# A change to a kernel

A Trainium2 kernel in Tile. Each change is traced through the code before it is run; then its result is given, and at the end why.

## The inputs

From the reference program:

~~~python
D_MODEL = 1024
BATCH = 1
SEQ = 256
DEPTH = 2
HEAD_DIM = 64
ROPE_THETA = 10000.0
GRID_W = 64
Q_BLOCK = 128
EPS = 1e-6
NEG_INF = -1e30
DA_HEADS = 4
GQ_HEADS = 8
GQ_KV = 2
DIL_GROUPS = ((128, 1), (512, 4), (2048, 16))
DIL_HEADS = 8
WIN_BLOCK = 64
NA_HEADS = 8
NA_ROWS = 8
NA_COLS = 16
NA_QC = 16
NA_KC_BLK = NA_QC + NA_COLS
N_BRANCH = 4
BRANCH_W = 512
D_FF = 2816
CONV_W = 3
A_QK = DA_HEADS * 2 * HEAD_DIM
A_V = DA_HEADS * 2 * HEAD_DIM
B_Q = GQ_HEADS * HEAD_DIM
B_KV = GQ_KV * HEAD_DIM
C_QKV = len(DIL_GROUPS) * DIL_HEADS * HEAD_DIM
D_QKV = NA_HEADS * HEAD_DIM
GATE_W = N_BRANCH * D_MODEL
PART_SIZES = (A_QK, A_QK, A_V, B_Q, B_KV, B_KV, C_QKV, C_QKV, C_QKV, D_QKV, D_QKV, D_QKV, GATE_W)
N_IN = sum(PART_SIZES)
kernel_name = 'hybrid_gated_mixer_encoder'
_drawn_inputs = setup_inputs
def setup_inputs(seed: int = 0) -> dict:
    key = jax.random.key(seed)
    ks = jax.random.split(key, 16)
    def nrm(k, shape, scale):
        return jax.random.normal(k, shape, jnp.float32) * scale
    return {
        'x': nrm(ks[0], (BATCH, SEQ, D_MODEL), 1.0),
        'norm1_g': 1.0 + nrm(ks[1], (DEPTH, D_MODEL), 0.02),
        'w_in': nrm(ks[2], (DEPTH, D_MODEL, N_IN), D_MODEL ** -0.5),
        'qk_g': 1.0 + nrm(ks[3], (DEPTH, N_BRANCH, 2, HEAD_DIM), 0.02),
        'lam': nrm(ks[4], (DEPTH, 4, HEAD_DIM), 0.1),
        'subln_g': 1.0 + nrm(ks[5], (DEPTH, 2 * HEAD_DIM), 0.02),
        'rpb': nrm(ks[6], (DEPTH, NA_HEADS, 2 * NA_ROWS - 1, 2 * NA_COLS - 1), 0.1),
        'w_branch': nrm(ks[7], (DEPTH, N_BRANCH, BRANCH_W, D_MODEL), BRANCH_W ** -0.5),
        'w_out': nrm(ks[8], (DEPTH, D_MODEL, D_MODEL), D_MODEL ** -0.5),
        'norm2_g': 1.0 + nrm(ks[9], (DEPTH, D_MODEL), 0.02),
        'w_up': nrm(ks[10], (DEPTH, D_MODEL, 2 * D_FF), D_MODEL ** -0.5),
        'conv_w': nrm(ks[11], (DEPTH, CONV_W, 2 * D_FF), CONV_W ** -0.5),
        'conv_b': nrm(ks[12], (DEPTH, 2 * D_FF), 0.02),
        'w_down': nrm(ks[13], (DEPTH, D_FF, D_MODEL), D_FF ** -0.5),
    }
def setup_inputs(seed=0):
    import zlib
    import numpy as np
    out = dict(_drawn_inputs(seed))
    spreads = {}
    factors = {'qk_g': 3.715, 'subln_g': 4.483, 'rpb': 4.034, 'norm2_g': 2.8, 'conv_b': 2.818}
    for name, (base, spread) in spreads.items():
        noise = np.random.default_rng([zlib.crc32(name.encode()), seed]).standard_normal(out[name].shape)
        drawn = base * np.exp(spread * noise) if base else spread * noise
        out[name] = jnp.asarray(drawn.astype(out[name].dtype))
    for name, factor in factors.items():
        out[name] = (out[name] * factor).astype(out[name].dtype)
    return out
~~~

## The kernel

This version passes the check below.

~~~python
import math
from contextlib import ExitStack
import numpy as np
import concourse.bass as bass
import concourse.tile as tile
from concourse import mybir
from concourse.masks import make_identity
F32 = mybir.dt.float32
F32R = mybir.dt.float32r
AF = mybir.ActivationFunctionType
ALU = mybir.AluOpType
AX = mybir.AxisListType
DM = 1024
S = 256
DEPTH = 2
HD = 64
DFF = 2816
N_IN = 12544
EPS = 1e-6
BIG = 1e30
AQ, AK, AV, BQ, BKV, CQ, CK, CV, DQ, DK, DV, GATES = (
    0, 512, 1024, 1536, 2048, 2304, 3840, 5376, 6912, 7424, 7936, 8448)
MA, MB, MC, MD = range(4)
LOAD_AHEAD = 3
def constants():
    i = np.arange(256)
    tok = 64 * (i % 4) + 4 * (i // 4 % 16) + i // 64
    tile_tok = tok.reshape(2, 128).T
    def angles(pos, dim):
        inv = np.float32(10000.0) ** (-(np.arange(0, dim, 2, dtype=np.float32) / np.float32(dim)))
        return (pos.astype(np.float32)[..., None] * inv.astype(np.float32)).astype(np.float32)
    def half_split(a):
        c, s = np.cos(a), np.sin(a)
        return np.concatenate([c, c], -1), np.concatenate([-s, s], -1)
    rope = np.zeros((128, 2, 2, 2, 64), np.float32)
    rope[:, 0, 0], rope[:, 0, 1] = half_split(angles(tile_tok, 64))
    cr, sr = half_split(angles(tile_tok // 64, 32))
    cc, sc = half_split(angles(tile_tok % 64, 32))
    rope[:, 1, 0] = np.concatenate([cr, cc], -1)
    rope[:, 1, 1] = np.concatenate([sr, sc], -1)
    p = np.arange(128)
    cb = 2 * np.arange(2)[None] + p[:, None] // 64
    c = 16 * cb + p[:, None] // 4 % 4 * 4 + p[:, None] // 16 % 4
    kc = np.clip(16 * cb - 8, 0, 32)[..., None] + np.arange(32)
    start = np.clip(c - 8, 0, 48)[..., None]
    maskd = np.where((kc >= start) & (kc < start + 16), 0.0, BIG).astype(np.float32)
    maskc = np.zeros((128, 2, 384), np.float32)
    cls = p // 4 % 4
    same = np.where(cls[:, None] == cls[None, :64], 0.0, BIG)
    for a in range(2):
        maskc[:, a, :256] = np.where(np.abs(tile_tok[:, a][:, None] - tok[None]) <= 64, 0.0, BIG)
        maskc[:64, a, 320:] = same[:64]
        maskc[64:, a, 256:320] = same[64:]
    perm = np.zeros((128, 128), np.float32)
    perm[64 * (p // 64) + 16 * (3 - p % 4) + 15 - (4 * (p // 4 % 4) + p // 16 % 4), p] = 1.0
    return np.concatenate([rope.reshape(128, -1), maskd.reshape(128, -1), perm], 1), maskc
def half(a, t):
    return a[..., t * 128:(t + 1) * 128]
def four(p):
    return p.rearrange("p (k n) -> p k n", k=4)
class Trunk:
    def __init__(self, tc, ctx, d):
        self.tc, self.nc, self.d = tc, tc.nc, d
        pool = lambda name, bufs, **kw: ctx.enter_context(tc.tile_pool(name=name, bufs=bufs, **kw))
        self.cp = pool("consts", 1)
        self.wp = pool("weights", 5)
        self.ap = pool("acts", 1)
        self.tp = pool("temps", 2)
        self.pp = pool("psum", 1, space=bass.MemoryType.PSUM)
        self.n = 0
        self.pairs = set()
        self.hold = {}
        self.late = set()
        self.jobs = []
        self.sched = {}
    def name(self, s):
        self.n += 1
        return f"{s}_{self.n}"
    def sb(self, pool, tag, shape, dt=F32, bufs=None):
        kw = {} if bufs is None else {"bufs": bufs}
        return pool.tile(shape, dt, tag=tag, name=self.name(tag), **kw)
    def t4(self, shape, dt=F32):
        return self.sb(self.ap, "t4", shape, dt, bufs=14)
    def ps(self, tag, shape=(128, 512)):
        bufs = {"mm": 4, "s": 1, "tp": 2, "o": 1}[tag]
        return self.pp.tile(list(shape), F32, tag=tag, name=self.name(tag), bufs=bufs)
    def small(self, tag, cols, bufs=4):
        return self.sb(self.tp, "sm_" + tag, [128, cols], F32, bufs=bufs)
    def setup(self):
        nc, d = self.nc, self.d
        self.x = self.cp.tile([128, 2, DM], F32, tag="x", name="x")
        self.ident = self.cp.tile([128, 128], F32, tag="ident", name="ident")
        make_identity(nc, self.ident)
        self.mhalf = self.cp.tile([128, 8], F32, tag="mhalf", name="mhalf")
        nc.gpsimd.memset(self.mhalf, -0.5)
        self.cst = self.cp.tile([128, 704], F32, tag="cst", name="cst")
        self.maskc = self.cp.tile([128, 2, 384], F32, tag="maskc", name="maskc")
        self.rope = self.cst[:, :512].rearrange("p (m c t d) -> p m c t d", m=2, c=2, t=2)
        self.maskd = self.cst[:, 512:576].rearrange("p (t k) -> p t k", t=2)
        self.perm = self.cst[:, 576:]
        self.hTh = self.cp.tile([128, 8, S], F32R, tag="hTh", name="hTh")
        self.hTl = self.cp.tile([128, 8, S], F32R, tag="hTl", name="hTl")
        self.tab = self.cp.tile([128, 3, 2, 2, 2, 64], F32, tag="tab", name="tab")
        self.dtab = self.cp.tile([128, 64], F32, tag="dtab", name="dtab")
        self.cwT = self.cp.tile([128, 4, 44], F32, tag="cwT", name="cwT")
    def late_setup(self):
        nc, d = self.nc, self.d
        nc.sync.dma_start(self.cst, d["cst"])
        nc.sync.dma_start(self.maskc, d["maskc"])
    def dram(self, name, offset, ap):
        t = self.d[name]
        return bass.AP(t.tensor, offset, ap)
    def rows(self, name, u, c0, n):
        return self.dram(name, u * DM + c0, [[4 * DM, 16], [64 * DM, 4], [1, n]])
    def load_g(self, l, which):
        g = self.sb(self.cp, "gbc", [128, DM], F32, bufs=1)
        self.nc.sync.dma_start(g, self.dram(which, l * DM, [[0, 128], [1, DM]]))
        return g
    def rsqrt_mean(self, dst, ss, n):
        nc = self.nc
        nc.gpsimd.tensor_scalar(dst, ss, EPS, None, op0=ALU.add)
        nc.gpsimd.tensor_tensor(dst, dst, self.mhalf[:, :n], ALU.pow)
    def prologue(self, l):
        nc = self.nc
        qkg = self.sb(self.cp, "qkg", [128, 4, 2, 64], F32, bufs=1)
        nc.sync.dma_start(qkg, self.dram("qk_g", l * 512, [[0, 128], [1, 512]]))
        lam = self.sb(self.cp, "lam", [128, 4, 64], F32, bufs=1)
        nc.sync.dma_start(lam, self.dram("lam", l * 256, [[0, 128], [1, 256]]))
        self.sg = self.sb(self.cp, "sg", [128, 1], F32, bufs=2)
        nc.sync.dma_start(self.sg, self.dram("subln_g", l * 128, [[1, 128], [1, 1]]))
        self.lambda_init = 0.8 - 0.6 * math.exp(-0.3 * l)
        for m in (MB, MA, MC):
            for k in range(2):
                f = 1.0
                if k == 0:
                    f = -0.125 if m == MC else 0.125
                g = qkg[:, m, k, :]
                for t in range(2):
                    nc.vector.scalar_tensor_tensor(
                        self.tab[:, m, k, 0, t, :], self.rope[:, m % 2, 0, t, :], f, g, op0=ALU.mult, op1=ALU.mult)
                    w = 16 if m == MB else 32
                    v = lambda a: a.rearrange("p (a b w) -> p a b w", b=2, w=w)
                    for b in range(2):
                        nc.vector.scalar_tensor_tensor(
                            v(self.tab[:, m, k, 1, t, :])[:, :, b, :], v(self.rope[:, m % 2, 1, t, :])[:, :, b, :], f,
                            v(g)[:, :, 1 - b, :], op0=ALU.mult, op1=ALU.mult)
        nc.vector.scalar_tensor_tensor(self.dtab, qkg[:, MD, 0, :], -0.125, qkg[:, MD, 1, :], op0=ALU.mult, op1=ALU.mult)
        pr = self.sb(self.tp, "lamp", [128, 2, 64], F32, bufs=1)
        lv = lam.rearrange("p (a b) d -> p a b d", b=2)
        nc.vector.tensor_tensor(pr, lv[:, :, 0, :], lv[:, :, 1, :], ALU.mult)
        s2 = self.small("lam", 2, 2)
        nc.vector.tensor_reduce(s2, pr, AX.X, ALU.add)
        nc.scalar.activation(s2, s2, AF.Exp)
        self.neglam = self.sb(self.cp, "neglam", [128, 1], F32, bufs=2)
        nc.vector.tensor_tensor(self.neglam, s2[:, 1:2], s2[:, 0:1], ALU.subtract)
        nc.vector.tensor_scalar(self.neglam, self.neglam, -self.lambda_init, None, op0=ALU.add)
        nc.vector.tensor_scalar(self.sg, self.sg, 1.0 - self.lambda_init, None, op0=ALU.mult)
    def bias_loads(self, l):
        self.braw = []
        for t in range(2):
            raw = self.t4([128, 8, 125])
            for s in range(2):
                cb = 2 * t + s
                off = l * 3720 + 124 + min(max(16 * cb - 8, 0), 32) - 16 * cb
                for r in range(4):
                    self.nc.sync.dma_start(raw[64 * s + 16 * r:64 * s + 16 * r + 16],
                                           self.dram("rpb", off + 31 * r, [[1, 16], [465, 8], [1, 125]]))
            self.braw.append(raw)
    def neigh_bias(self, slots=None):
        self.G = self.sb(self.ap, "G", [128, 4096], F32, bufs=1)
        self.dbias = self.G[:, :2048].rearrange("p (t h k) -> p t h k", t=2, h=8)
        for i in range(4):
            t, h = i // 2, 4 * (i % 2)
            p = self.ps(("s", "tp", "tp", "o")[i])
            self.nc.tensor.matmul(p[:, :500], self.perm, self.braw[t][:, h:h + 4, :], start=True, stop=True)
            if slots is None:
                self.bias_out(p, t, h)
            else:
                self.at(slots + i, 2, lambda p=p, t=t, h=h: self.bias_out(p, t, h, (self.last_split,)))
    def bias_out(self, p, t, h, after=None):
        base, mb = p[:], self.maskd[:, t, :]
        mk = bass.AP(mb.tensor, mb.offset, [mb.ap[0], (0, 4), (4, 8), (1, 4)])
        for j in range(4):
            rows = bass.AP(base.tensor, base.offset + 125 * j, [base.ap[0], (31, 4), (4, 8), (1, 4)])
            out = self.dbias[:, t, h + j, :].rearrange("p (u c r) -> p r c u", u=4, c=8)
            with self.behind(after):
                self.nc.vector.tensor_tensor(out, mk, rows, ALU.subtract)
    def conv_params(self, l):
        nc = self.nc
        raw = self.t4([44, 4, 128])
        nc.sync.dma_start(raw[:, 0:3, :], self.dram("conv_w", l * 3 * 2 * DFF, [[128, 44], [2 * DFF, 3], [1, 128]]))
        nc.sync.dma_start(raw[:, 3, :], self.dram("conv_b", l * 2 * DFF, [[128, 44], [1, 128]]))
        self.cwraw = raw
    def conv_transpose(self):
        p = self.ps("tp")
        for j in range(4):
            self.nc.tensor.transpose(p[:, j * 44:(j + 1) * 44], self.cwraw[:, j, :], self.ident[:44, :44])
        self.nc.vector.tensor_copy(self.cwT, p[:, :176].rearrange("p (j c) -> p j c", j=4))
    def add_jobs(self, *jobs):
        self.jobs.extend(jobs)
    def load(self, j):
        if j >= len(self.jobs):
            return
        job = self.jobs[j]
        job["w"] = self.sb(self.wp, "w", [128, 2048], F32, bufs=3)
        for dst, src in job["src"](job["w"][:]):
            self.nc.sync.dma_start(dst, src)
    def split(self, i):
        j, c = divmod(i, 2)
        if j >= len(self.jobs):
            return
        job = self.jobs[j]
        hi = self.sb(self.wp, "hi", [128, 1024], F32R, bufs=5)
        lo = self.sb(self.wp, "lo", [128, 1024], F32R, bufs=5)
        w = job["w"][:, c * 1024:(c + 1) * 1024]
        self.nc.scalar.copy(hi, w)
        self.last_split = self.nc.vector.tensor_tensor(lo, w, hi[:].bitcast(F32), ALU.subtract).ins
        job.setdefault("hl", []).append((hi, lo))
    def at(self, j, q, fn):
        self.sched.setdefault((j, q), []).append(fn)
    def fat(self, s, fn):
        j = math.floor(s)
        self.at(j, int((s - j) * 4), fn)
    def run(self):
        for j in range(1, LOAD_AHEAD):
            self.load(j)
        for i in range(3):
            self.split(i)
        for j, job in enumerate(self.jobs):
            first, second = j in self.pairs, j - 1 in self.pairs
            self.load(j + LOAD_AHEAD)
            if not second:
                self.split(2 * j + 3)
            for fn in self.sched.get((j, -1), []):
                fn()
            for q in range(4):
                src, sq = job, q
                if first:
                    src, sq = self.jobs[j + q // 2], q % 2
                elif second:
                    src, sq = self.jobs[j - 1 + q // 2], 2 + q % 2
                src["mm"](src["hl"], sq)
                if q == 1 and j not in self.late:
                    with self.behind(self.hold.get((j, 0))):
                        self.split(2 * j + (3 if second else 4))
                for fn in self.sched.get((j, q), []):
                    fn()
            if second:
                with self.behind(self.hold.get((j, 1))):
                    if j in self.late:
                        self.split(2 * j + 3)
                    self.split(2 * j + 4)
    def behind(self, last):
        stack = ExitStack()
        for i in last or ():
            stack.enter_context(self.tc.issue_after(i))
        return stack
    def mm3(self, out, xh, xl, wh, wl, first, last, stationary_w=False):
        mm = self.nc.tensor.matmul
        if stationary_w:
            mm(out, wh, xh, start=first, stop=False)
            mm(out, wl, xh, start=False, stop=False)
            mm(out, wh, xl, start=False, stop=last)
        else:
            mm(out, xh, wh, start=first, stop=False)
            mm(out, xh, wl, start=False, stop=False)
            mm(out, xl, wh, start=False, stop=last)
    def tok_block(self, src, xs, kt0, nkt, tot, out, cols, tile_major=False, local=False):
        steps = [(k, t) for k in range(nkt) for t in range(2)]
        if tile_major:
            steps = [(k, t) for t in range(2) for k in range(nkt)]
        per = len(steps) // 4
        nh = nkt // 2
        def mm(hl, q):
            xh, xl = xs()
            o = out()
            hv, lv = ([hl[h][i].rearrange("p (k n) -> p k n", k=nh) for h in range(len(hl))] for i in range(2))
            todo = steps[q * per:(q + 1) * per]
            if tile_major and isinstance(o[1], tuple) and q >= 2:
                todo = [(k, 1) for k in range(nkt)]
            for k, t in todo:
                kt = kt0 + k
                kx = k if local else kt
                h, lo = hv[k // nh], lv[k // nh]
                parts = [(o[t], 0, cols)] if not isinstance(o[t], tuple) else [(o[t][i], i * cols // 2, cols // 2) for i in range(2)]
                if tile_major and len(parts) == 2:
                    parts = [parts[q - 2]]
                for p, c0, cn in parts:
                    self.mm3(p[:, :cn], half(xh[:, kx, :], t), half(xl[:, kx, :], t), h[:, k % nh, c0:c0 + cn], lo[:, k % nh, c0:c0 + cn], kt == 0, kt == tot - 1)
        return {"src": src, "mm": mm}
    def wsrc(self, name, base, ld, row0, nkt, col0, cols):
        def src(w):
            return [(w.rearrange("p (k n) -> p k n", k=nkt),
                     self.dram(name, base + row0 * ld + col0, [[ld, 128], [128 * ld, nkt], [1, cols]]))]
        return src
    def in_block(self, l, col0, tile_major=False):
        cell = {}
        def out():
            if "o" not in cell:
                cell["o"] = [self.ps("mm"), self.ps("mm")]
            return cell["o"]
        xs = lambda: (self.hTh, self.hTl)
        for h in range(2):
            self.add_jobs(self.tok_block(self.wsrc("w_in", l * DM * N_IN, N_IN, h * 512, 4, col0, 512),
                                         xs, h * 4, 4, 8, out, 512, tile_major=tile_major))
        return cell
    def norm_vec(self, t, g, ss, n):
        nc = self.nc
        rs = self.small("nr", 1)
        nc.vector.tensor_scalar(rs, ss[:, 0:1], ss[:, 1:2], EPS, op0=ALU.add, op1=ALU.add)
        if n == 3:
            nc.vector.tensor_tensor(rs, rs, ss[:, 2:3], ALU.add)
        nc.gpsimd.tensor_tensor(rs, rs, self.mhalf[:, :1], ALU.pow)
        xn = self.t4([128, DM])
        for i in range(2):
            s = slice(i * 512, (i + 1) * 512)
            nc.vector.scalar_tensor_tensor(xn[:, s], self.x[:, t, s], rs[:, 0:1], g[i] if isinstance(g, list) else g[:, s], op0=ALU.mult, op1=ALU.mult)
        return xn
    def norm_tr(self, t, xn, by_token=False):
        for i in range(2):
            p = self.ps("mm")
            for k in range(4):
                self.nc.tensor.transpose(p[:, k * 128:(k + 1) * 128], xn[:, i * 512 + k * 128:i * 512 + (k + 1) * 128], self.ident)
            hl = [a[:, i * 4:i * 4 + 4, :] for a in (self.hTh, self.hTl)]
            if not by_token:
                last = self.evac_split([(four(p), *(half(a, t) for a in hl))])
                continue
            pv = p.rearrange("p (k u c r) -> p u k c r", k=4, u=2, c=16)
            tv = [a.rearrange("p k (r c u) -> p u k c r", r=4, c=16) for a in hl]
            last = self.evac_split([(pv[:, u], tv[0][:, 2 * t + u], tv[1][:, 2 * t + u]) for u in range(2)])
        return last
    def evac_split(self, parts, scale=None):
        nc = self.nc
        for p, h, lo in parts:
            i0 = nc.scalar.copy(h, p) if scale is None else nc.scalar.activation(h, p, AF.Copy, scale=scale)
        for p, h, lo in parts:
            if scale is None:
                i1 = nc.vector.tensor_tensor(lo, p, h.bitcast(F32), ALU.subtract)
            else:
                i1 = nc.vector.scalar_tensor_tensor(lo, p, scale, h.bitcast(F32), op0=ALU.mult, op1=ALU.subtract)
        return i0.ins, i1.ins
    def sumsq(self, t, cols, ss, i):
        junk = self.sb(self.tp, "sq", [128, 512], F32, bufs=1)
        self.nc.scalar.activation(junk[:, :cols.stop - cols.start], self.x[:, t, cols], AF.Square, scale=1.0 / 32.0,
                                  accum_out=ss[:, i:i + 1])
    def qk_vec(self, p, t, m, k, nh, res):
        nc = self.nc
        w = nh * 64
        sq = self.sb(self.tp, "sq", [128, 512], F32, bufs=1)
        nc.scalar.activation(sq[:, :w], p[:, :w], AF.Square, scale=0.125)
        rs = self.small("qr", 8)
        hv = lambda a: a.rearrange("p (h d) -> p h d", d=64)
        nc.vector.tensor_reduce(rs[:, :nh], hv(sq[:, :w]), AX.X, ALU.add)
        self.rsqrt_mean(rs[:, :nh], rs[:, :nh], nh)
        qn = self.sb(self.tp, "qn", [128, 512], F32, bufs=3)
        nc.vector.tensor_tensor(hv(qn[:, :w]), hv(p[:, :w]), rs[:, :nh].unsqueeze(2).to_broadcast([128, nh, 64]), ALU.mult)
        if m == MD:
            if k == 1:
                nc.vector.tensor_tensor(hv(qn[:, :w]), hv(qn[:, :w]),
                                        self.dtab.unsqueeze(1).to_broadcast([128, nh, 64]), ALU.mult)
        else:
            t2 = self.sb(self.tp, "t2", [128, 512], F32, bufs=1)
            hw = 16 if m == MB else 32
            rv = lambda a: a.rearrange("p (h b w) -> p h b w", b=2, w=hw)
            tv = lambda a: a.rearrange("p (a b w) -> p a b w", b=2, w=hw)
            na = 64 // (2 * hw)
            for a in range(na):
                for b in range(2):
                    o = t2[:, :w].rearrange("p (h a b w) -> p h a b w", a=na, b=2, w=hw)[:, :, a, b, :]
                    i = qn[:, :w].rearrange("p (h a b w) -> p h a b w", a=na, b=2, w=hw)[:, :, a, 1 - b, :]
                    sv = tv(self.tab[:, m, k, 1, t, :])[:, a, b, :]
                    nc.vector.tensor_tensor(o, i, sv.unsqueeze(1).to_broadcast([128, nh, hw]), ALU.mult)
            nc.vector.tensor_tensor(hv(qn[:, :w]), hv(qn[:, :w]),
                                    self.tab[:, m, k, 0, t, :].unsqueeze(1).to_broadcast([128, nh, 64]), ALU.mult)
            nc.vector.tensor_tensor(qn[:, :w], qn[:, :w], t2[:, :w], ALU.add)
        res[t] = qn
    def qk_transpose(self, res, t, dst, m, k):
        nc = self.nc
        qn = res[t]
        p = self.ps("tp")
        if m == MB and k == 1:
            dup = self.sb(self.tp, "t2", [128, 512], F32, bufs=1)
            src = qn[:, :128].rearrange("p (g d) -> p g d", g=2).unsqueeze(2).to_broadcast([128, 2, 2, 64])
            nc.vector.tensor_copy(dup[:, :256].rearrange("p (g r d) -> p g r d", g=2, r=2), src)
            for i in range(2):
                nc.tensor.transpose(p[:, i * 128:(i + 1) * 128], dup[:, i * 128:(i + 1) * 128], self.ident)
            nc.scalar.copy(dst[:, :2, t * 128:(t + 1) * 128], p[:, :256].rearrange("p (k n) -> p k n", k=2))
            return
        for i in range(4):
            nc.tensor.transpose(p[:, i * 128:(i + 1) * 128], qn[:, i * 128:(i + 1) * 128], self.ident)
        if m == MD and k == 0:
            src = p.rearrange("p (k u c j) -> p u k c j", k=4, u=2, c=4)
            out = dst.rearrange("p k (c u j) -> p u k c j", c=4, u=4)
            for u in range(2):
                nc.scalar.copy(out[:, 2 * t + u], src[:, u])
            return
        nc.scalar.copy(dst[:, :, t * 128:(t + 1) * 128], p.rearrange("p (k n) -> p k n", k=4))
    def unit(self, u):
        return {"S": lambda: self.score(u), "T": lambda: self.transp(u), "V": lambda: self.pv(u)}
    def score(self, u):
        nc = self.nc
        m, t = u["m"], u["t"]
        st = u["st"]
        p = self.ps("s")
        e = self.sb(self.tp, "e", [128, 512], F32, bufs=3)
        u["e"] = e
        if "sums" not in st:
            st["sums"] = {}
        if t not in st["sums"]:
            st["sums"][t] = self.small("sums", 8)
        sums = st["sums"][t]
        ts_ = slice(t * 128, (t + 1) * 128)
        if m == MC:
            h = u["h"]
            pr, r = h // 2, slice(64 * (h % 2), 64 * (h % 2) + 64)
            nc.tensor.matmul(p[:, :256], st["qT"][0][r, pr, ts_], st["kT"][0][r, pr, :], start=True, stop=True)
            for b in range(2):
                bs = slice(t * 128 + 64 * b, t * 128 + 64 * b + 64)
                for g in (1, 2):
                    c0 = 256 + 64 * ((g - 1) if b == 0 else (2 - g))
                    nc.tensor.matmul(p[64 * b:64 * b + 64, c0:c0 + 64], st["qT"][g][r, pr, bs], st["kT"][g][r, pr, bs], start=True, stop=True)
            mn = self.small("mn", 4)
            nc.vector.tensor_tensor_reduce(e[:, :384], p[:, :384], self.maskc[:, t, :], 1.0, 3e38, ALU.add, ALU.min, mn[:, 0:1])
            nc.scalar.activation(e[:, :384], e[:, :384], AF.Exp, scale=-1.0, bias=mn[:, 0:1], accum_out=sums[:, h:h + 1])
            return
        if m == MD:
            mn = self.small("mn", 4)
            heads = [2 * i + u["k"] for i in range(4)]
            r = slice(64 * u["k"], 64 * u["k"] + 64)
            for i, h in enumerate(heads):
                kv = st["kT"][0][r, h // 2, :].rearrange("p (u x) -> p u x", u=4)
                for s in range(2):
                    cb = 2 * t + s
                    c0 = min(max(16 * cb - 8, 0), 32)
                    nc.tensor.matmul(p[64 * s:64 * s + 64, i * 128:(i + 1) * 128], st["qT"][0][r, h // 2, 64 * cb:64 * cb + 64],
                                     kv[:, :, c0:c0 + 32], start=True, stop=True)
            for i, h in enumerate(heads):
                s = slice(i * 128, (i + 1) * 128)
                nc.vector.tensor_tensor_reduce(e[:, s], p[:, s], self.dbias[:, t, h, :], 1.0, 3e38, ALU.add, ALU.min, mn[:, i:i + 1])
                nc.scalar.activation(e[:, s], e[:, s], AF.Exp, scale=-1.0, bias=mn[:, i:i + 1], accum_out=sums[:, h:h + 1])
            return
        k = u["k"]
        h0 = 4 * (k // 2) + k % 2
        heads = (h0, h0 + 2)
        r = slice(64 * (h0 % 2), 64 * (h0 % 2) + 64)
        for i, h in enumerate(heads):
            kp = h // 4 if m == MB else h // 2
            nc.tensor.matmul(p[:, i * 256:(i + 1) * 256], st["qT"][0][r, h // 2, ts_], st["kT"][0][r, kp, :], start=True, stop=True)
        mn = self.small("mn", 4)
        nc.vector.tensor_reduce(mn[:, :2], p.rearrange("p (c k) -> p c k", c=2), AX.X, ALU.max, negate=True)
        for i, h in enumerate(heads):
            s = slice(i * 256, (i + 1) * 256)
            nc.scalar.activation(e[:, s], p[:, s], AF.Exp, bias=mn[:, i:i + 1], accum_out=sums[:, h:h + 1])
        if m == MA and k % 2 == 1:
            cf = self.small("cf", 4)
            sv = sums[:, h0 - 1:h0 + 3].rearrange("p (h c) -> p h c", c=2)
            nc.vector.reciprocal(cf[:, 0:2], sv[:, :, 1])
            nc.vector.scalar_tensor_tensor(cf[:, 2:4], sv[:, :, 0], self.neglam_l[u["l"]][:, 0:1], cf[:, 0:2], op0=ALU.mult, op1=ALU.mult)
            e0 = st["prev"]
            for i in range(2):
                s = slice(i * 256, (i + 1) * 256)
                nc.vector.scalar_tensor_tensor(e[:, s], e[:, s], cf[:, 2 + i:3 + i], e0[:, s], op0=ALU.mult, op1=ALU.add)
        st["prev"] = e
    def transp(self, u):
        nc = self.nc
        if u["m"] == MA and u["k"] % 2 == 0:
            return
        n = 3 if u["m"] == MC else 4
        p = self.ps("tp")
        e = u["e"]
        for i in range(n):
            nc.tensor.transpose(p[:, i * 128:(i + 1) * 128], e[:, i * 128:(i + 1) * 128], self.ident)
        pt = self.sb(self.tp, "pt", [128, 512], F32, bufs=2)
        nc.vector.tensor_copy(pt[:, :n * 128], p[:, :n * 128])
        u["pt"] = pt
    def pv(self, u):
        nc = self.nc
        if u["m"] == MA and u["k"] % 2 == 0:
            return
        m, t, st, pt = u["m"], u["t"], u["st"], u["pt"]
        o = st.setdefault("o", {})
        if t not in o:
            o[t] = self.ps("o")
        o = o[t]
        v = st["v"]
        blk = lambda i: pt[:, i * 128:(i + 1) * 128]
        if m == MC:
            h = u["h"]
            s = slice(h * 64, (h + 1) * 64)
            for i in range(2):
                nc.tensor.matmul(o[:, s], blk(i), v[0][:, i, s], start=i == 0, stop=False)
            for b in range(2):
                nc.tensor.matmul(o[64 * b:64 * b + 64, s], blk(2)[:, 64 * b:64 * b + 64], v[1 + b][:, t, s], start=False, stop=True)
        elif m == MD:
            for i in range(4):
                h = 2 * i + u["k"]
                hs = slice(h * 64, (h + 1) * 64)
                for s in range(2):
                    nc.tensor.matmul(o[64 * s:64 * s + 64, hs], blk(i)[:, 64 * s:64 * s + 64], v[1 + t][:, s, hs], start=True, stop=True)
        elif m == MA:
            for c in range(2):
                h = u["k"] - 1 + c
                s = slice(h * 128, (h + 1) * 128)
                for i in range(2):
                    nc.tensor.matmul(o[:, s], blk(2 * c + i), v[0][:, i, s], start=i == 0, stop=i == 1)
        else:
            for c in range(2):
                h = 4 * (u["k"] // 2) + u["k"] % 2 + 2 * c
                s = slice(h * 64, (h + 1) * 64)
                vs = slice((h // 4) * 64, (h // 4) * 64 + 64) if m == MB else s
                for i in range(2):
                    nc.tensor.matmul(o[:, s], blk(2 * c + i), v[0][:, i, vs], start=i == 0, stop=i == 1)
        if u["last"]:
            self.finish(u, o)
    def finish(self, u, o):
        nc = self.nc
        m, t, st = u["m"], u["t"], u["st"]
        sums = st["sums"][t]
        nh = 4 if m == MA else 8
        d = 512 // nh
        hv = lambda a: a.rearrange("p (h d) -> p h d", d=d)
        if "osb" not in st:
            st["osb"] = self.t4([128, 2, 512])
        osb = st["osb"]
        r = self.small("rcp", 8)
        if m == MA:
            nc.vector.reciprocal(r[:, :4], sums.rearrange("p (h c) -> p h c", c=2)[:, :, 0])
            sq = self.sb(self.tp, "sq", [128, 512], F32, bufs=1)
            nc.vector.tensor_tensor(hv(osb[:, t, :]), hv(o[:]), r[:, :4].unsqueeze(2).to_broadcast([128, 4, 128]), ALU.mult)
            nc.scalar.activation(sq, osb[:, t, :], AF.Square, scale=1.0 / math.sqrt(128.0))
            rr = self.small("rr", 4)
            nc.vector.tensor_reduce(rr, hv(sq[:]), AX.X, ALU.add)
            self.rsqrt_mean(rr[:, :4], rr[:, :4], 4)
            nc.vector.tensor_tensor(hv(osb[:, t, :]), hv(osb[:, t, :]), rr.unsqueeze(2).to_broadcast([128, 4, 128]), ALU.mult)
        else:
            nc.vector.reciprocal(r, sums)
            nc.vector.tensor_tensor(hv(osb[:, t, :]), hv(o[:]), r.unsqueeze(2).to_broadcast([128, 8, 64]), ALU.mult)
    def o_transpose(self, st, m, t):
        nc = self.nc
        if "oTh" not in st:
            st["oTh"] = self.t4([128, 4, S], F32R)
            st["oTl"] = self.t4([128, 4, S], F32R)
        p = self.ps("tp")
        for i in range(4):
            nc.tensor.transpose(p[:, i * 128:(i + 1) * 128], st["osb"][:, t, i * 128:(i + 1) * 128], self.ident)
        oh, ol = st["oTh"][:], st["oTl"][:]
        if m == MD:
            pv = p.rearrange("p (k s u j) -> p s k u j", k=4, s=2, u=4)
            v = lambda a: a.rearrange("p k (u t s j) -> p t s k u j", u=4, t=2, s=2)[:, t]
            self.evac_split([(pv[:, s], v(oh)[:, s], v(ol)[:, s]) for s in range(2)])
        else:
            self.evac_split([(four(p), half(oh, t), half(ol, t))], scale=st["scale"][:, 0:1] if m == MA else None)
    def layer(self, l):
        nc = self.nc
        base = len(self.jobs)
        J = lambda s: base + s
        if not hasattr(self, "neglam_l"):
            self.neglam_l, self.sg_l = {}, {}
        def start():
            if l == 0:
                self.late_setup()
                self.bias_loads(0)
            self.prologue(l)
            if l == 0:
                self.neigh_bias()
            self.neglam_l[l] = self.neglam
            self.sg_l[l] = self.sg
        stt = [{"qT": [], "kT": [], "v": []} for _ in range(4)]
        slot = [0]
        def qk(m, k, col0, tile_major=False):
            cell = self.in_block(l, col0, tile_major)
            slot[0] += 2
            e = slot[0] - 1
            res = {}
            c2 = {}
            def vec(t):
                self.qk_vec(cell["o"][t], t, m, k, 8, res)
            def tr(t):
                if "d" not in c2:
                    c2["d"] = self.t4([128, 4, S])
                    stt[m]["kT" if k else "qT"].append(c2["d"])
                self.qk_transpose(res, t, c2["d"], m, k)
            self.at(J(e), 3, lambda: vec(0))
            self.at(J(e), 3, lambda: vec(1))
            self.at(J(e + 2), 0, lambda: tr(0))
            self.at(J(e + 2), 2, lambda: tr(1))
        def vblock(m, col0, g=0):
            cell = self.in_block(l, col0)
            slot[0] += 2
            e = slot[0] - 1
            def ev():
                v = stt[m]["v"]
                if g == 0:
                    v.append(self.t4([128, 2, 512]))
                elif g == 1:
                    v.extend([self.t4([128, 2, 512]), self.t4([128, 2, 512])])
                for t in range(2):
                    o = cell["o"][t]
                    if g == 0:
                        nc.scalar.copy(v[0][:, t, :], o)
                        continue
                    for b in range(2):
                        r = slice(64 * b, 64 * b + 64)
                        w = r if g == 1 else slice(64 - 64 * b, 128 - 64 * b)
                        nc.scalar.copy(v[1 + b][w, t, :], o[r])
            def windows():
                v = stt[MD]["v"]
                for i in range(2):
                    v.append(self.t4([128, 2, 512]))
                for cb in range(4):
                    c0 = min(max(16 * cb - 8, 0), 32)
                    for u in range(4):
                        nc.sync.dma_start(v[1 + cb // 2][32 * u:32 * u + 32, cb % 2, :],
                                          v[0][64 * (u % 2) + c0:64 * (u % 2) + c0 + 32, u // 2, :])
            self.at(J(e), 3, ev)
            if m == MD:
                self.at(J(e + 1), 1, windows)
        def bkv():
            cell = {}
            def out():
                if "o" not in cell:
                    cell["o"] = [self.ps("mm"), self.ps("mm")]
                return cell["o"]
            self.add_jobs(self.tok_block(self.wsrc("w_in", l * DM * N_IN, N_IN, 0, 8, BKV, 256),
                                         lambda: (self.hTh, self.hTl), 0, 8, 8, out, 256))
            slot[0] += 1
            e = slot[0] - 1
            res, c2 = {}, {}
            def vec():
                v = self.t4([128, 2, 128])
                stt[MB]["v"].append(v)
                for t in range(2):
                    self.qk_vec(cell["o"][t], t, MB, 1, 2, res)
                    nc.scalar.copy(v[:, t, :], cell["o"][t][:, 128:256])
            def tr(t):
                if "d" not in c2:
                    c2["d"] = self.t4([128, 2, S])
                    stt[MB]["kT"].append(c2["d"])
                self.qk_transpose(res, t, c2["d"], MB, 1)
            self.at(J(e), 3, vec)
            self.at(J(e + 2), 0, lambda: tr(0))
            self.at(J(e + 2), 2, lambda: tr(1))
        def gate(i, c, first):
            cell = self.in_block(l, GATES + i * DM + c * 512)
            slot[0] += 2
            e = slot[0] - 1
            def ev():
                if first and c == 0:
                    self.G = self.sb(self.ap, "G", [128, 4096], F32, bufs=1)
                for t in range(2):
                    nc.scalar.activation(self.gslice(c, t), cell["o"][t], AF.Tanh, scale=0.5)
            self.at(J(e), 3, ev)
        def branch(i, c, first):
            cell = {}
            def out():
                if "o" not in cell:
                    cell["o"] = [self.ps("mm"), self.ps("mm")]
                return cell["o"]
            xs = lambda: (stt[i]["oTh"], stt[i]["oTl"])
            self.add_jobs(self.tok_block(self.wsrc("w_branch", (l * 4 + i) * 512 * DM, DM, 0, 4, c * 512, 512),
                                         xs, 0, 4, 4, out, 512))
            slot[0] += 1
            e = slot[0] - 1
            def ev():
                for t in range(2):
                    g, mg = self.gslice(c, t), self.mslice(c, t)
                    if first:
                        nc.vector.scalar_tensor_tensor(mg, g, 1.0, cell["o"][t], op0=ALU.add, op1=ALU.mult)
                    else:
                        nc.vector.scalar_tensor_tensor(g, g, 1.0, cell["o"][t], op0=ALU.add, op1=ALU.mult)
                        nc.vector.tensor_tensor(mg, mg, g, ALU.add)
            self.at(J(e), 3, ev)
        def units(m, s0, step=1):
            n = {MA: 4, MB: 4, MC: 8, MD: 2}[m]
            i = 0
            for t in range(2):
                for k in range(n):
                    u = {"m": m, "t": t, "st": stt[m], "l": l, "last": k == n - 1, ("h" if m == MC else "k"): k}
                    s = s0 + i * step
                    self.fat(J(s), lambda u=u: self.score(u))
                    self.fat(J(s + 1.25), lambda u=u: self.transp(u))
                    self.fat(J(s + 2), lambda u=u: self.pv(u))
                    i += 1
        def scale_a():
            stt[MA]["scale"] = self.sg_l[l]
        self.pairs.add(J(0))
        qk(MD, 0, DQ, tile_major=True)
        qk(MD, 1, DK)
        vblock(MD, DV)
        qk(MB, 0, BQ)
        bkv()
        qk(MA, 0, AQ)
        qk(MA, 1, AK)
        vblock(MA, AV)
        for g in range(3):
            qk(MC, 0, CQ + g * 512)
            qk(MC, 1, CK + g * 512)
        for g in range(3):
            vblock(MC, CV + g * 512, g)
        if l + 1 < DEPTH:
            self.at(J(54), -1, lambda: self.bias_loads(l + 1))
        self.at(J(0), -1, start)
        self.at(J(20), -1, scale_a)
        units(MD, 6)
        units(MB, 14)
        units(MA, 22)
        units(MC, 31, 0.9)
        for n, i in enumerate((MD, MB, MA, MC)):
            if i != MC:
                for c in range(2):
                    gate(i, c, n == 0)
                for t in range(2):
                    self.at(J(slot[0] - 2), t, lambda i=i, t=t: self.o_transpose(stt[i], i, t))
                for c in range(2):
                    branch(i, c, n == 0)
            else:
                for c in range(2):
                    gate(i, c, n == 0)
                    if c == 0:
                        for t in range(2):
                            self.at(J(slot[0] - 1), t, lambda i=i, t=t: self.o_transpose(stt[i], i, t))
                    branch(i, c, n == 0)
        ns = slot[0]
        mt = {}
        def merged_t(i, t):
            if i not in mt:
                mt[i] = (self.t4([128, 4, S], F32R), self.t4([128, 4, S], F32R))
            p = self.ps("tp")
            for k in range(4):
                nc.tensor.transpose(p[:, k * 128:(k + 1) * 128], self.mslice(i, t)[:, k * 128:(k + 1) * 128], self.ident)
            self.evac_split([(four(p), half(mt[i][0][:], t), half(mt[i][1][:], t))], scale=0.5)
        for t in range(2):
            self.at(J(ns - 3), 1 + t, lambda t=t: merged_t(0, t))
            self.at(J(ns), t, lambda t=t: merged_t(1, t))
        acc = {}
        def wout_out(c):
            def out():
                if c not in acc:
                    acc[c] = [self.ps("mm"), self.ps("mm")]
                    if c == 1:
                        acc[c][1] = (acc[c][1], self.ps("o"))
                return acc[c]
            return out
        for kh in range(2):
            for c in range(2):
                self.add_jobs(self.tok_block(self.wsrc("w_out", l * DM * DM, DM, kh * 512, 4, c * 512, 512),
                                             lambda kh=kh: mt[kh], kh * 4, 4, 8, wout_out(c), 512,
                                             tile_major=(kh == 1), local=True))
        sst = {}
        def resid(t, cols, src, i):
            if t not in sst:
                sst[t] = self.small("ss", 4)
            xs = self.x[:, t, cols]
            nc.vector.tensor_tensor(xs, xs, src, ALU.add)
            self.sumsq(t, cols, sst[t], i)
        def out_c0(t):
            resid(t, slice(0, 512), acc[0][t], 0)
        def pre_norm2():
            self.g2 = self.load_g(l, "norm2_g")
            self.conv_params(l)
        def out_c1(t, h):
            if t == 0 and h == 1:
                resid(0, slice(512, 1024), acc[1][0], 1)
            elif t == 1:
                resid(1, slice(512 + h * 256, 768 + h * 256), acc[1][1][h][:, :256], 1 + h)
            if h == 1:
                last = self.norm_tr(t, self.norm_vec(t, self.g2, sst[t], 2 + t), by_token=True)
                self.hold[J(ns + 3), t] = last
                if t == 1:
                    if l + 1 < DEPTH:
                        self.neigh_bias(J(ns + 5))
        self.at(J(40), -1, pre_norm2)
        self.at(J(ns + 1), 3, self.conv_transpose)
        self.pairs.add(J(ns + 2))
        self.late.add(J(ns + 3))
        self.at(J(ns + 2), 1, lambda: out_c0(0))
        self.at(J(ns + 2), 3, lambda: out_c1(0, 1))
        self.at(J(ns + 3), 1, lambda: out_c0(1))
        self.at(J(ns + 3), 2, lambda: out_c1(1, 0))
        self.at(J(ns + 3), 3, lambda: out_c1(1, 1))
        slot[0] += 4
        gh = {}
        def up(c):
            cell = {}
            def src(w):
                wv = w.rearrange("p (z k n) -> p z k n", z=2, k=8)
                b0 = l * DM * 2 * DFF
                return [(wv[:, z], self.dram("w_up", b0 + z * DFF + c * 128, [[2 * DFF, 128], [128 * 2 * DFF, 8], [1, 128]]))
                        for z in range(2)]
            def mm(hl, q):
                if "o" not in cell:
                    cell["o"] = self.ps("mm")
                o = cell["o"]
                z = q // 2
                hv, lv = (a.rearrange("p (k n) -> p k n", k=8) for a in hl[z])
                for k in range(4 * (q % 2), 4 * (q % 2) + 4):
                    self.mm3(o[:, z * 256:(z + 1) * 256], self.hTh[:, k, :], self.hTl[:, k, :], hv[:, k, :], lv[:, k, :],
                             k == 0, k == 7, stationary_w=True)
            def post():
                o = cell["o"]
                y = self.sb(self.tp, "e", [128, 512], F32, bufs=3)
                cw = lambda j, z: self.cwT[:, j, z * 22 + c:z * 22 + c + 1]
                for z in range(2):
                    b = z * 256
                    nc.scalar.activation(y[:, b:b + 256], o[:, b:b + 256], AF.Identity, scale=cw(1, z), bias=cw(3, z))
                    nc.vector.scalar_tensor_tensor(y[:, b + 1:b + 256], o[:, b:b + 255], cw(0, z), y[:, b + 1:b + 256],
                                                   op0=ALU.mult, op1=ALU.add)
                    nc.vector.scalar_tensor_tensor(y[:, b:b + 255], o[:, b + 1:b + 256], cw(2, z), y[:, b:b + 255],
                                                   op0=ALU.mult, op1=ALU.add)
                s = self.sb(self.tp, "pt", [128, 512], F32, bufs=2)
                nc.scalar.activation(s[:, :256], y[:, :256], AF.Silu)
                nc.vector.tensor_tensor(s[:, 256:], s[:, :256], y[:, 256:], ALU.mult)
                if c % 4 == 0:
                    gh[c // 4] = (self.t4([128, 4, S], F32R), self.t4([128, 4, S], F32R))
                h, lo = (a[:, c % 4, :].rearrange("p (u c r) -> p r c u", u=4, c=16) for a in gh[c // 4])
                g = s[:, 256:].rearrange("p (r c u) -> p r c u", r=4, c=16)
                nc.scalar.copy(h, g)
                nc.vector.tensor_tensor(lo, g, h.bitcast(F32), ALU.subtract)
            self.add_jobs({"src": src, "mm": mm})
            slot[0] += 1
            self.at(J(slot[0] - 1), 3, post)
        for c in range(22):
            up(c)
        dacc = []
        def down(i):
            def mm(hl, q):
                if not dacc:
                    dacc.extend([self.ps("s"), self.ps("tp"), self.ps("tp"), self.ps("o")])
                steps = [(k, t) for k in range(2) for t in range(2)]
                pairs = [(steps[q][0], steps[q][1], c) for c in range(2)]
                if i == 9:
                    pairs = [(q % 2, q // 2, c) for c in range(2)]
                if i == 10:
                    pairs = [(k, q // 2, q % 2) for k in range(2)]
                for k, t, c in pairs:
                    kt = 2 * i + k
                    g, gl = gh[kt // 4]
                    sl = slice(t * 128, (t + 1) * 128)
                    cs = slice(c * 512, (c + 1) * 512)
                    self.mm3(dacc[2 * t + c][:, :], g[:, kt % 4, sl], gl[:, kt % 4, sl], hl[k][0][:, cs], hl[k][1][:, cs], kt == 0, kt == 21)
            self.add_jobs({"src": self.wsrc("w_down", l * DFF * DM, DM, i * 256, 2, 0, 1024), "mm": mm})
            slot[0] += 1
        for i in range(11):
            down(i)
        e = slot[0] - 1
        sst2 = {}
        def fin(t, c):
            cs = slice(c * 512, (c + 1) * 512)
            xs = self.x[:, t, cs]
            nc.vector.tensor_tensor(xs, xs, dacc[2 * t + c], ALU.add)
            if l + 1 == DEPTH:
                for u in (2 * t, 2 * t + 1):
                    (nc.sync, nc.scalar)[u % 2].dma_start(self.rows("out", u, c * 512, 512), self.x[64 * (u % 2):64 * (u % 2) + 64, t, cs])
                return
            if c == 0:
                sst2[t] = self.small("ss", 4)
            self.sumsq(t, cs, sst2[t], c)
            if c == 1:
                xn = self.norm_vec(t, self.g1, sst2[t], 2)
                if t == 0:
                    self.hold[J(e), 0] = self.norm_tr(0, xn)
                else:
                    self.at(J(e + 1), 0, lambda: self.norm_tr(1, xn))
        if l + 1 < DEPTH:
            def lg():
                self.g1 = self.load_g(l + 1, "norm1_g")
            self.at(J(e - 12), -1, lg)
        self.pairs.add(J(e - 1))
        for t in range(2):
            for c in range(2):
                self.at(J(e - 1 + t), 2 + c, lambda t=t, c=c: fin(t, c))
    def gslice(self, c, t):
        o = 2048 + c * 1024 + t * 512
        return self.G[:, o:o + 512]
    def mslice(self, c, t):
        o = c * 1024 + t * 512
        return self.G[:, o:o + 512]
    def first_norm(self):
        nc, d = self.nc, self.d
        warm = self.small("warm", 1, 1)
        nc.scalar.activation(warm, self.mhalf[:, :1], AF.Exp)
        job = self.jobs[0]
        job["w"] = self.sb(self.wp, "w", [128, 2048], F32, bufs=3)
        (dst, src), = job["src"](job["w"][:])
        for t in range(2):
            for u in (2 * t, 2 * t + 1):
                nc.sync.dma_start(self.x[64 * (u % 2):64 * (u % 2) + 64, t, :], self.rows("x", u, 0, DM))
            nc.sync.dma_start(dst[:, 2 * t:2 * t + 2], bass.AP(src.tensor, src.offset + t * 256 * N_IN, [src.ap[0], (src.ap[1][0], 2), src.ap[2]]))
            if t == 0:
                row = self.t4([1, DM])
                nc.scalar.dma_start(row, self.dram("norm1_g", 0, [[DM, 1], [1, DM]]))
        ones = self.small("ones", 128, 1)[:1]
        nc.gpsimd.memset(ones, 1.0)
        g = [self.ps("mm") for i in range(2)]
        for i in range(2):
            nc.tensor.matmul(g[i], ones, row[:, i * 512:(i + 1) * 512], start=True, stop=True)
        for t in range(2):
            ss = self.small("ss", 4)
            for i in range(2):
                self.sumsq(t, slice(i * 512, (i + 1) * 512), ss, i)
            xn = self.norm_vec(t, g, ss, 2)
            if t == 0:
                self.norm_tr(0, xn)
            else:
                self.at(0, 0, lambda: self.norm_tr(1, xn))
def trunk_kernel(tc, d):
    with ExitStack() as ctx:
        k = Trunk(tc, ctx, d)
        for l in range(DEPTH):
            k.layer(l)
        k.setup()
        k.first_norm()
        k.run()
_INS = ["x", "norm1_g", "w_in", "qk_g", "lam", "subln_g", "rpb", "w_branch", "w_out", "norm2_g", "w_up", "conv_w", "conv_b", "w_down"]
def build(shapes):
    import concourse.bacc as _bacc
    nc = _bacc.Bacc("TRN2", target_bir_lowering=False, num_devices=1)
    d = {n: nc.dram_tensor(f"in_{n}_dram", s, mybir.dt.float32, kind="ExternalInput").ap() for n, s in shapes.items()}
    d["out"] = nc.dram_tensor("out_0_dram", (1, S, DM), mybir.dt.float32, kind="ExternalOutput").ap()
    with tile.TileContext(nc, schedule_with_timeline_sim=True) as tc:
        trunk_kernel(tc, d)
    return nc
def kernel(**inputs):
    from concourse.bass_utils import run_bass_kernel_spmd as _run
    arrays = {n: np.ascontiguousarray(inputs[n]) for n in _INS}
    arrays["cst"], arrays["maskc"] = constants()
    nc = build({n: a.shape for n, a in arrays.items()})
    r = _run(nc, [{f"in_{n}_dram": a for n, a in arrays.items()}], core_ids=[0])
    return r.results[0]["out_0_dram"]
~~~

## The check

Each version is built for the chip and then run in the instruction-level simulator with its race detector on. The run must end, and the outputs must be finite and agree with the reference within bounds. A version can fail by a data race, a semaphore race, a deadlock, NaN or inf, wrong values, a read of memory that it has not written, or a refusal by the build. The simulator fills memory that was never written with NaN and refuses most reads of bytes that still belong to an earlier tile. Tile gives a tile its slot at its first write; tiles of one tag take their slots in the order in which the code first writes them, while other ready work may be reordered; a deadlock over slots is found when the kernel is built. The race detector takes semaphore waits and drains, with what follows from them, as order. Queue order serves between TensorE's matmuls and transposes, except in the row-tile case below; on another engine it does not order a compute instruction's write after an earlier compute instruction's read, whatever the distance. It also counts as data races, when nothing orders them, two engines on one PSUM bank and 32-partition quadrant, reads included; two matmuls from different row tiles of one tiling mode into one bank and quadrant; and two Pool instructions in which different Q7 cores both read or both write the same 16 partitions, the cores being counted from each operand's start partition. A wait on an engine's compute instruction covers its earlier compute instructions. Most reads of SBUF or PSUM bytes last written under another tensor's name are refused, padding included.

## Change 1, to the kernel above

~~~diff
--- before.py
+++ after.py
@@ -683,6 +683,21 @@
                     i += 1
         def scale_a():
             stt[MA]["scale"] = self.sg_l[l]
+        def mix(i, first=False):
+            if i != MC:
+                for c in range(2):
+                    gate(i, c, first)
+                for t in range(2):
+                    self.at(J(slot[0] - 2), t, lambda i=i, t=t: self.o_transpose(stt[i], i, t))
+                for c in range(2):
+                    branch(i, c, first)
+                return
+            for c in range(2):
+                gate(i, c, first)
+                if c == 0:
+                    for t in range(2):
+                        self.at(J(slot[0] - 1), t, lambda i=i, t=t: self.o_transpose(stt[i], i, t))
+                branch(i, c, first)
         self.pairs.add(J(0))
         qk(MD, 0, DQ, tile_major=True)
         qk(MD, 1, DK)
@@ -692,34 +707,23 @@
         qk(MA, 0, AQ)
         qk(MA, 1, AK)
         vblock(MA, AV)
+        mix(MD, True)
         for g in range(3):
             qk(MC, 0, CQ + g * 512)
             qk(MC, 1, CK + g * 512)
         for g in range(3):
             vblock(MC, CV + g * 512, g)
+        mix(MB)
+        mix(MA)
+        mix(MC)
         if l + 1 < DEPTH:
             self.at(J(54), -1, lambda: self.bias_loads(l + 1))
         self.at(J(0), -1, start)
         self.at(J(20), -1, scale_a)
         units(MD, 6)
-        units(MB, 14)
-        units(MA, 22)
-        units(MC, 31, 0.9)
-        for n, i in enumerate((MD, MB, MA, MC)):
-            if i != MC:
-                for c in range(2):
-                    gate(i, c, n == 0)
-                for t in range(2):
-                    self.at(J(slot[0] - 2), t, lambda i=i, t=t: self.o_transpose(stt[i], i, t))
-                for c in range(2):
-                    branch(i, c, n == 0)
-            else:
-                for c in range(2):
-                    gate(i, c, n == 0)
-                    if c == 0:
-                        for t in range(2):
-                            self.at(J(slot[0] - 1), t, lambda i=i, t=t: self.o_transpose(stt[i], i, t))
-                    branch(i, c, n == 0)
+        units(MB, 10)
+        units(MA, 18, 1.25)
+        units(MC, 37, 0.9)
         ns = slot[0]
         mt = {}
         def merged_t(i, t):
~~~

### Trace

1. The diff, hunk by hunk.
   - Hunk 1 adds `mix(i, first)`. It holds the old gate / `o_transpose` / branch sequence, with `J(slot[0] - 2)` and, for MC, `J(slot[0] - 1)`. It touches tags "mm", "tp", "t4" and "G".
   - Hunk 2 moves `mix(MD, True)` before the MC projections, and places `mix(MB)`, `mix(MA)`, `mix(MC)` before the units.
   - Hunk 2 also changes attention starts: MB from 14 to 10, MA from 22 to 18 at step 1.25, MC from 31 to 37. Tags "s", "e", "tp", "pt", "o" and "t4" follow those starts.

2. The slot table by hand, layer 0 with base = 0.
   - Before mixing: MD q 0-1 (e=1), MD k 2-3 (e=3), MD v 4-5 (e=5), MB q 6-7 (e=7), `bkv` 8 (e=8), MA q 9-10, MA k 11-12, MA v 13-14.
   - `mix(MD)`: gates 15-18, branches 19-20, `o_transpose` at 17.
   - MC q/k: 21-32. MC v: 33-38.
   - `mix(MB)`: 39-44, transposes at 41. `mix(MA)`: 45-50, transposes at 47.
   - `mix(MC)`: gate 51-52, branch 53, gate 54-55, branch 56. So ns = 57, as before: 15+6+18+18 = 57 in either order. The tail slots do not move.

3. G under the earlier `mix(MD)`. The gate's `ev` at (16,3) makes a new G with `bufs=1`. The old G holds `dbias`, read by MD scores at 6, 7, 8 and 9. All those reads are written in the code before (16,3), so the slot is released. The MD branches then write `mslice` at 19 and 20; later branches add into the same `self.G`, and nothing replaces it before `neigh_bias` at (60,3). Closed.

4. MD's `o_transpose` at 17: is `osb` ready? MD units start at 6, 7, 8, 9 and pv runs at 8 to 11, so `finish` for t=1 is at 11. Closed by `self.fat(J(s + 2), ...)`.

5. MB units at 10: are their operands complete?
   - q: e=7, so `tr(0)` is at (9,0) and `tr(1)` at (9,2). Complete.
   - v: `vec` at (8,3). Complete.
   - k: `bkv` has e=8 and `self.at(J(e + 2), 0, lambda: tr(0))`, `self.at(J(e + 2), 2, lambda: tr(1))`. These are (10,0) and (10,2).
   - The first MB unit has t=0, k=0, s=10, so `fat` gives floor 10 and quarter 0: `score` runs at (10,0). `tr(0)` was appended there earlier, so it goes first and makes the tile `[128, 2, S]`.
   - It writes only `dst[:, :2, t * 128:(t + 1) * 128]`, columns 0 to 127. `score` then issues `nc.tensor.matmul(p[:, i * 256:(i + 1) * 256], ..., st["kT"][0][r, kp, :], ...)`, which reads all 256 columns.
   - Columns 128 to 255 are written only at (10,2), by `tr(1)`, later in the traced code.

6. Can Tile's scheduling rescue this? Dependencies follow access history in code order. The matmul comes first, so the later `nc.scalar.copy` into columns 128-255 is a write after a read and must wait for the matmul. The order is thus fixed the wrong way on every schedule. In the old code MB scores began at 14, after (10,2). The suspicion is confirmed.

7. What do the unread-for columns hold? The t4 tiles first written before kT_MB are row, xn0, xn1, two `braw`, MD qT, kT, v0, v1, v2, MB v, MB qT and MD `osb`: 13. kT_MB is the 14th of 14 slots. It gets either a fresh slot, whose second half was never written, or a slot of a released tile, whose bytes belong to that tile. Either way it is a read of data the tile never received. If the read is let through on a fresh slot, NaN would follow into `p` and the Exp.

8. MA units at 18, step 1.25: k's `tr(1)` is at (14,2), v at (14,3), q at 12. Scores run 18 to 26.75 and pv up to 28.75. `scale_a` at 20 precedes the use at 47. The `prev` e tile is consumed by the next unit, and at (20,2) unit 1's `transp` is appended before unit 2's `score`, so three "e" slots serve. Closed.

9. MC units at 37, step 0.9: k2's `tr(1)` is at (34,2), the last v at (38,3), first pv at 39. Those inputs close. The last unit is i=15: s = 37 + 13.5 = 50.5, so pv and `finish` fall at 52.5, which is (52,2). `mix(MC)` schedules `o_transpose` at `J(slot[0] - 1)` = 52 with q = t, so t=1 is at (52,1).
   - `finish` for t=0 at i=7 (45.3) makes `osb`, but `osb[:, 1, :]` is written at (52,2). The transpose at (52,1) reads it before. A second fault of the same kind, by one quarter.

10. Could a slot deadlock at build come earlier? Count live "t4" tiles.
    - At 41: six MC q/k, three MC v, `osb` of MB and MA, `cwraw` (from 40) and the two oT tiles of MB: 14 of 14. MB's `osb` then goes, and its oT pair after 44.
    - At 47: nine MC, `osb` of MC and MA, `cwraw`, two oT tiles: 14 again.
    - At 52: nine MC, `osb` of MC, `cwraw`, two oT: 13.
    - At 17: three MA, three MB, `osb` of MD and MB, two oT: 10.
    The bound is met but not passed. Tag "o": MD ends at 11, MB pv 12-19, MA's first allocating pv at 21.25, MC from 39; its one bank is handed on in order. No cycle is seen.

11. PSUM banks: "mm" still holds two accumulators per projection, each released by its evacuation at quarter 3. No new pair of engines enters a bank outside Tile's tracking. The added operands are old ones in a different order, legal where they stand.

12. Weighing. The first fault met is MB's score at (10,0), reading the half of kT that `tr(1)` fills at (10,2), fixed on every schedule. The `osb` read at (52,1) is second. No build failure is visible ahead of them, and because the reads are tracked as ordered, a race is not the form. The forecast is a refused read of unwritten or stale bytes, with NaN as the nearest alternative if the slot is fresh and the read is let through.

Verdict before the run: it reads memory that it has not written, or goes out of bounds (chance of passing: 2 in 100).

### Result

The version read memory that it had not written, or went out of bounds.

~~~text
RuntimeError: Attempt to read data for sbuf tensor t4_171_932 (id: 150) accessed memory that's partially uninitialized
~~~

## Trying a fix

Step 5 found it: counted through the code, `t4_171` is MB's kT, first written by `tr(0)` at (10,0), and "partially uninitialized" is its columns 128-255. Starting MB at 10.5 puts scoring after `tr(1)`. Step 9's `osb` slip is mended too, with MC's step 0.875.

~~~diff
--- before.py
+++ after.py
@@ -722,7 +722,7 @@
         self.at(J(20), -1, scale_a)
         units(MD, 6)
-        units(MB, 10)
+        units(MB, 10.5)
         units(MA, 18, 1.25)
-        units(MC, 37, 0.9)
+        units(MC, 37, 0.875)
         ns = slot[0]
         mt = {}
~~~

At (10,2) `tr(1)` was appended before `score`, so kT is whole. MB ends at 19.5, before MA's first `pv` at 21.25. MC's last `finish` moves to 52.125, quarter 0, ahead of the transpose at (52,1); first `pv` stays at 39. The "t4" count still peaks at 14 of 14, at 41 and 47. The main remaining risk is a slot cycle at that full count. Chance of passing: 88 in 100.

The patched version passed the check.

The pass confirms the half-slot MB delay; the patched version was not run on a chip. The patch cures both faults and gives up only half a job slot of MB's earlier start. The step 0.875 puts the last `finish` one quarter before the transpose at (52,1), but no run tested that hunk alone. Holding that transpose back to (52,3) would also have served.

## Why change 1 failed

The rule comes from the code's order and the message: every column that a matmul reads must have an earlier traced write. For `osb[:, 1, :]` the same rule, taken from the code alone, asks that `finish` be traced before `o_transpose` of t=1. In the original kernel `units(MB, 14)` protected the key tile.

A chip would be harmed (not run): from the code, heads 0 and 2 of the first 128 token slots would be scored against whatever bytes lay in the second half of `kT`.

The trace in hindsight. The forecast was right, and steps 5 and 6 decided it. One count in step 10 is too high: at 52 the six MC q/k tiles are no longer live, since the last MC score is at (50,2), so the live `t4` tiles there are three MC v, `osb`, `cwraw` and two oT, 7 and not 13. The peak of 14 at 41 and 47 stands, so the conclusion does not change. The result settles step 7's doubt in favour of a refused read of uninitialized bytes rather than NaN passing on. The failing run did not reach step 9's second fault.

To carry over. When attention work is moved earlier in a slot schedule, check each first consumer against the last of the quarter-slots that fill its operand, here both halves of a key tile, and the last producer against the moved reader.
